# Two-layer conditioned transformer with attention, convolution, spatial gating and gated feed-forward

A Trainium2 kernel in raw Bass for eight cores, and a series of changes to it. Each change is traced through the code, then its result is given.

The kernel keeps the residual `xT` and the normalised `hT` in SBUF, for sample columns and two prompt blocks. Layer 0 mixes by attention plus a short convolution, layer 1 by a spatial gate, and each layer ends in `ffn_pass`, which streams up-slabs through `S[1]` and `S[0]` and down-weights through two buffers. Each call to `P.add` appends an operation to one engine's stream and records dependencies on earlier operations that touched overlapping boxes, so the order in which Python emits the calls fixes which value each read sees. `bank()` hands out the PSUM banks of its current list, at first all eight, in rotation and skips those in `held`. Norms, projections and convolutions are cut into small closures in `side`, `nq`, `fill`, `ng` and `fq`, which are popped between other work.

## The inputs

The reference program's inputs, by name, type and shape, before any split over the cores:

~~~text
x_prompt: float32 [16, 256, 1024]
x_sample: float32 [4, 2048, 1024]
cache_k: float32 [4, 1, 512, 2, 64]
cache_v: float32 [4, 1, 512, 2, 64]
c: float32 [4, 1024]
c_ctx: float32 [1024]
ada_w: float32 [2, 1024, 6144]
ada_b: float32 [2, 6144]
norm_mix_g: float32 [2, 1024]
norm_ffn_g: float32 [2, 1024]
w_in_even: float32 [1, 1024, 2304]
q_norm_g: float32 [1, 64]
k_norm_g: float32 [1, 64]
sink_logit: float32 [1, 8]
short_conv_w: float32 [1, 3, 512]
w_out_even: float32 [1, 1024, 1024]
w_in_odd: float32 [1, 1024, 2048]
gmlp_norm_g: float32 [1, 1024]
w_spatial: float32 [1, 8, 128, 128]
b_spatial: float32 [1, 8, 128]
w_out_odd: float32 [1, 1024, 1024]
w_up: float32 [2, 1024, 5632]
ffn_conv_w: float32 [2, 3, 5632]
w_down: float32 [2, 2816, 1024]
~~~

## The kernel

This version passes the check below. Parts that the changes do not touch are left out, as marked.

~~~python
import math
from collections import deque
from contextlib import ExitStack
import numpy as np
import concourse.bass as bass
import concourse.mybir as mybir
from concourse.bass_utils import run_bass_kernel_spmd
F32 = mybir.dt.float32
BF16 = mybir.dt.bfloat16
U8 = mybir.dt.uint8
AF = mybir.ActivationFunctionType
ALU = mybir.AluOpType
ENGINES = ("pe", "act", "dve", "pool", "sp")
class Acc:
    __slots__ = ("ap", "parts")
    def __init__(self, ap, parts):
        self.ap = ap
        self.parts = parts
    def sub(self, ap):
        return Acc(ap, self.parts)
class T:
    def __init__(self, handle, name, shape, lo=None, hi=None, psum=False):
# ... lines 23 to 52 left out
    def whole(self):
        return self[tuple(slice(None) for _ in self.shape)]
def dram(ap):
    return Acc(ap, [])
def _overlap(b1, b2):
    for (l1, h1), (l2, h2) in zip(b1, b2):
        if h1 <= l2 or h2 <= l1:
            return False
    return True
def _covers(b1, b2):
    for (l1, h1), (l2, h2) in zip(b1, b2):
        if l1 > l2 or h1 < h2:
            return False
    return True
class Op:
    __slots__ = ("idx", "eng", "emit", "deps", "is_dma", "sig", "sem", "semval", "waits")
    def __init__(self, idx, eng, emit, is_dma):
        self.idx = idx
        self.eng = eng
        self.emit = emit
        self.deps = set()
        self.is_dma = is_dma
        self.sig = False
        self.sem = None
        self.semval = None
        self.waits = None
class Prog:
    def __init__(self, nc):
        self.nc = nc
        self.ops = []
        self.final_dmas = []
        self.tiles = []
# ... lines 85 to 96 left out
    def _inherit(self, t):
        for o in t.alias:
# ... lines 99 to 113 left out
            t.seen[o.name] = o.last
    def add(self, eng, emit, reads=(), writes=(), is_dma=False, after=()):
        op = Op(len(self.ops), eng, emit, is_dma)
        self.ops.append(op)
        for a in after:
            op.deps.add(a.idx)
        rd, wr = [], []
        for a in reads:
            for (t, box) in a.parts:
                (wr if t.psum else rd).append((t, box))
        for a in writes:
            wr.extend(a.parts)
        for (t, _) in rd + wr:
            self._inherit(t)
        for (t, b) in rd:
            for (box, oi, isw) in t.ents:
                if isw and _overlap(box, b):
                    op.deps.add(oi)
            t.ents.append((b, op.idx, False))
        for (t, b) in wr:
            keep = []
            for ent in t.ents:
                box, oi, isw = ent
                if oi == op.idx:
                    keep.append(ent)
                    continue
                if _overlap(box, b):
                    op.deps.add(oi)
                    if _covers(b, box):
                        continue
                keep.append(ent)
            keep.append((b, op.idx, True))
            t.ents = keep
        for (t, _) in rd + wr:
            t.last = op.idx
        op.deps.discard(op.idx)
        return op
    def mm(self, out, lhsT, rhs, start=True, stop=True, **kw):
        return self.add("pe", lambda e: e.matmul(out.ap, lhsT.ap, rhs.ap, start=start, stop=stop, **kw),
                        reads=[lhsT, rhs], writes=[out])
    def transpose(self, out, in_, ident):
        return self.add("pe", lambda e: e.transpose(out.ap, in_.ap, ident.ap),
                        reads=[in_, ident], writes=[out])
    def act(self, out, in_, func, bias=None, scale=None, accum_out=None):
        reads = [in_]
        kw = {}
        if bias is not None:
            if isinstance(bias, Acc):
                reads.append(bias)
                kw["bias"] = bias.ap
            else:
                kw["bias"] = bias
        if scale is not None:
            if isinstance(scale, Acc):
                reads.append(scale)
                kw["scale"] = scale.ap
            else:
                kw["scale"] = scale
        writes = [out]
        if accum_out is not None:
            writes.append(accum_out)
            kw["accum_out"] = accum_out.ap
        return self.add("act", lambda e: e.activation(out.ap, in_.ap, func, **kw), reads=reads, writes=writes)
    def tt(self, eng, out, in0, in1, op):
        return self.add(eng, lambda e: e.tensor_tensor(out.ap, in0.ap, in1.ap, op), reads=[in0, in1], writes=[out])
# ... lines 179 to 190 left out
    def stt(self, eng, out, in0, scalar, in1, op0, op1):
        reads = [in0, in1]
        sc = scalar
        if isinstance(scalar, Acc):
            reads.append(scalar)
            sc = scalar.ap
        return self.add(eng, lambda e: e.scalar_tensor_tensor(out.ap, in0.ap, sc, in1.ap, op0, op1),
                        reads=reads, writes=[out])
    def copy(self, eng, out, in_):
        if eng == "act":
            return self.add(eng, lambda e: e.copy(out.ap, in_.ap), reads=[in_], writes=[out])
        return self.add(eng, lambda e: e.tensor_copy(out.ap, in_.ap), reads=[in_], writes=[out])
    def recip(self, out, in_):
        return self.add("dve", lambda e: e.reciprocal(out.ap, in_.ap), reads=[in_], writes=[out])
    def memset(self, eng, out, val):
        return self.add(eng, lambda e: e.memset(out.ap, val), writes=[out])
    def dma(self, q, out, in_, final=False, after=()):
        op = self.add(q, lambda e: e.dma_start(out.ap, in_.ap), reads=[in_], writes=[out], is_dma=True, after=after)
        if final:
            self.final_dmas.append(op)
        return op
    def lower(self, sems):
# ... lines 213 to 216 left out
        waited = {e: {} for e in ENGINES}
        waited_dma = {e: set() for e in ENGINES}
        for op in ops:
            need_c = {}
            need_d = []
            for d in op.deps:
                p = ops[d]
                if p.is_dma:
                    if d not in waited_dma[op.eng]:
                        need_d.append(d)
                else:
# ... lines 228 to 291 left out
        def _(e):
            prog.emit_engine("sp", e)
        @block.tensor
        def _(e):
            prog.emit_engine("pe", e)
        @block.scalar
        def _(e):
            prog.emit_engine("act", e)
        @block.vector
        def _(e):
            prog.emit_engine("dve", e)
        @block.gpsimd
        def _(e):
            prog.emit_engine("pool", e)
D = 1024
KC = 8
EPS = 1e-6
DFF = 2816
NFC = 22
NS_IN = 1281
NPR = 256
XW = 1672
C_SA = 1
C_SB = 771
C_P = 1158
PST = 257
USABLE = 212800
class Tok:
    def __init__(self, name, c0, n, cond, pair=False, hc0=None):
        self.name = name
        self.c0 = c0
        self.n = n
        self.cond = cond
        self.pair = pair
        self.hc0 = c0 if hc0 is None else hc0
def cols(t, k, tok, base=None):
    c0 = tok.c0 if base is None else base
    if tok.pair:
        acc = t[:, k, c0:c0 + PST + NPR]
        v = t.h[:, k, c0:c0 + 2 * PST].rearrange("p (a c) -> p a c", a=2)[:, :, 0:NPR]
        return acc.sub(v)
    return t[:, k, c0:c0 + tok.n]
def flat(t, tok):
    acc = t[:, 0:tok.n]
    if tok.pair:
        return acc.sub(t.h[:, 0:2 * NPR].rearrange("p (a c) -> p a c", a=2))
    return acc
def slab_cols(s):
    j0 = 4 * s
    j1 = min(j0 + 4, NFC)
    return j0, j1
def build():
    nc = bass.Bass("TRN2", target_bir_lowering=False)
    def din(name, shape):
        return nc.dram_tensor(name, list(shape), F32, kind="ExternalInput")
    def dout(name, shape):
        return nc.dram_tensor(name, list(shape), F32, kind="ExternalOutput")
# ... lines 349 to 375 left out
    P = Prog(nc)
    es = ExitStack()
    with es:
        arena = es.enter_context(nc.sbuf_tensor("arena", [128, USABLE], U8))
        base = 16512
        sems = {}
        for e in ("pe", "act", "dve", "pool"):
            sems[e] = es.enter_context(nc.semaphore("s_" + e))
        for e, n in (("sp", 16), ("pool", 12)):
            sems["dma_" + e] = [es.enter_context(nc.semaphore(f"d_{e}{i}")) for i in range(n)]
        ps_all = es.enter_context(nc.psum_tensor("ps_b", [128, 8, 512], F32))
        banks = [T(ps_all[:, i, :], f"ps_b{i}", [128, 512], psum=True) for i in range(8)]
        bank_rr = [0]
        pool_banks = [list(range(8))]
        held = set()
        def bank(hold=False):
            ids = pool_banks[0]
            while True:
                i = ids[bank_rr[0] % len(ids)]
                bank_rr[0] += 1
                if i not in held:
                    break
            if hold:
                held.add(i)
            return banks[i]
        def release(b):
            held.discard(banks.index(b))
        def use_banks(ids):
            pool_banks[0] = list(ids)
        cur = [0]
        def al(name, shape, dt=F32):
            size = 4 if dt is F32 else 2
            for s_ in shape[1:]:
                size *= s_
            t = P.place(name, shape, dt, base, cur[0], USABLE)
            cur[0] += -(-size // 32) * 32
            return t
        xT = al("xT", [128, KC, XW])
        hT = al("hT", [128, KC, XW], BF16)
# ... lines 415 to 426 left out
        SL = cur[0]
        PB = SL + 49152
        class View:
            def __init__(self, t, off, shape):
# ... lines 431 to 436 left out
                ap = t.h[:, off:off + n]
                if len(shape) == 2:
                    ap = ap.rearrange("p (a b) -> p a b", a=shape[0])
                elif len(shape) == 3:
                    ap = ap.rearrange("p (a b c) -> p a b c", a=shape[0], b=shape[1])
                self.ap = ap
                self.n = n
            def __getitem__(self, idx):
                return self.t[:, self.off:self.off + self.n].sub(self.ap[idx])
# ... lines 446 to 451 left out
        SMALL_N = o_
        def sl(name, shape, off, dt=BF16):
            return P.place(name, shape, dt, base, SL + off, PB)
        def pb(name, shape, off, dt=F32):
            return P.place(name, shape, dt, base, PB + off, USABLE)
# ... lines 457 to 464 left out
        S = [sl("S0", [128, KC, 1024], 0), sl("S1", [128, KC, 1024], 16384), sl("S2", [128, KC, 1024], 32768)]
        ada_f = [pb(f"ada_f{i}", [128, 2, KC, 512], 16384 * i, BF16) for i in range(2)]
        mixT = pb("mixT", [128, KC, XW], 0, BF16)
        KT = pb("KT", [128, 1804], 26752, BF16)
# ... lines 469 to 484 left out
        PT = [pb(f"PT{i}", [128, 2, 512], 52896 + 2048 * i, BF16) for i in range(4)]
        ON = [pb(f"ON{i}", [128, 4, 2, 64], 61088 + 1024 * i, BF16) for i in range(2)]
# ... lines 487 to 493 left out
        n1_tm = [sl(f"n1_tm{i}", [128, 384], 41984 + 1536 * i, F32) for i in range(4)]
        uT = pb("uT", [128, KC, XW], 0, BF16)
        gvn = pb("gvn", [128, D], 26752)
        bsp = pb("bsp", [128, 8, 128], 30848)
# ... lines 498 to 502 left out
        sqg = pb("sqg", [128, KC, 385], 59520, BF16)
        rsg = [pb(f"rsg{i}", [128, 385], 65696 + 1568 * i) for i in range(3)]
        tmg = [pb(f"tmg{i}", [128, 385], 70400 + 1568 * i) for i in range(4)]
        act1 = pb("act1", [128, NFC, 772], 0, BF16)
        tf1 = [pb(f"tf1_{i}", [128, 456], 33984 + 1824 * i) for i in range(6)]
        wdn1 = [pb(f"wdn1_{i}", [128, NFC, 256], 45056 + 11264 * i, BF16) for i in range(2)]
        SA0 = Tok("sa0", C_SA, 384, 0)
        SA1 = Tok("sa1", C_SA + 384, 384, 0)
        SB = Tok("sb", C_SB, 385, 0)
        PP = Tok("p", C_P, 512, 1, pair=True)
        P0 = Tok("p0", C_P, NPR, 1)
        P1 = Tok("p1", C_P + PST, NPR, 1)
        SX = Tok("sx", 0, 129, 0)
        def mod_ap(l, m, k, j):
            return modv[:, l, m * KC + k:m * KC + k + 1, j]
        def ada_half(l, m, hf, wt, b):
            for fc in range(4):
                for k in range(KC):
                    P.mm(b[:, 2 * fc:2 * fc + 2], wt(k, fc), scb[:, k, :], start=(k == 0), stop=(k == KC - 1))
            c0 = m * KC + 4 * hf
            for j in range(2):
                src = b[:, 0:8].sub(b.h[:, 0:8].rearrange("p (c j) -> p c j", j=2)[:, :, j])
                P.tt("dve", modv[:, l, c0:c0 + 4, j], src, sv["adab"][:, l, c0:c0 + 4], ALU.add)
        def ada_gmod(l, which):
            gt = sv["gmix"] if which == 0 else sv["gffn"]
            for j in range(2):
                sc = modv[:, l, (1 + 3 * which) * KC:(2 + 3 * which) * KC, j]
                P.stt("dve", gmod[:, l, which, :, j], sc, 1.0, gt[:, l, :], ALU.add, ALU.mult)
        def nrm_sq(src, tok, sq):
            n = tok.n
            P.act(sq[:, :, 0:n], src[:, :, tok.c0:tok.c0 + n], AF.Square)
        def nrm_mm(tok, sq, b):
            n = tok.n
            for k in range(KC):
                P.mm(b[:, 0:n], ones_bf[:, :], sq[:, k, 0:n], start=(k == 0), stop=(k == KC - 1))
        def nrm_rs(tok, b, rs):
            n = tok.n
            P.act(rs[:, 0:n], b[:, 0:n], AF.Ln, bias=epst[:, 0:1], scale=1.0 / D)
            P.act(rs[:, 0:n], rs[:, 0:n], AF.Exp, scale=-0.5)
        def nrm_ab(l, which, tok, src, dst, rs, tms, hbase=None, light=False):
            n = tok.n
            j = tok.cond
            h0 = tok.c0 if hbase is None else hbase
            def a(k):
                eng = "pool" if light or k % 2 == 1 else "dve"
                P.tt(eng, tms[k % len(tms)][:, 0:n], src[:, k, tok.c0:tok.c0 + n], rs[:, 0:n], ALU.mult)
            def b(k):
                tm = tms[k % len(tms)]
                h_ = dst[:, k, h0:h0 + n]
                g_ = gmod[:, l, which, k:k + 1, j]
                s_ = mod_ap(l, 3 * which, k, j)
                if light or k % 2 == 0:
                    P.act(h_, tm[:, 0:n], AF.Identity, bias=s_, scale=g_)
                else:
                    P.ts("dve", h_, tm[:, 0:n], g_, s_, ALU.mult, ALU.add)
            out = [lambda: a(0), lambda: a(1)]
            for k in range(2, KC):
                out.append(lambda k=k: (a(k), b(k - 2)))
            return out + [lambda: b(KC - 2), lambda: b(KC - 1)]
        def norm_list(l, which, toks, src, dst, sq, rss, tms, hbases=None, light=False, joint=False):
            items = []
            bs = {}
            def mm_(i):
                bs[i] = bank(hold=True)
                nrm_mm(toks[i], sq, bs[i])
            def rs_(i):
                nrm_rs(toks[i], bs[i], rss[i])
                release(bs[i])
            for i, tok in enumerate(toks):
                items.append(lambda i=i: nrm_sq(src, toks[i], sq))
                if joint:
                    items.append(lambda i=i: (mm_(i), rs_(i)))
                else:
                    items.append(lambda i=i: mm_(i))
            if not joint:
                items.append(lambda: [rs_(i) for i in range(len(toks))])
            for i, tok in enumerate(toks):
                items += nrm_ab(l, which, tok, src, dst, rss[i], tms, None if hbases is None else hbases[i], light)
            return items
        def dup(dst, src):
            P.copy("pool", hT[:, :, dst:dst + 1], hT[:, :, src:src + 1])
        def oproj(slab, srcT, tok, o, l, gate_m, b, kn=KC):
            n = tok.n
            for k in range(KC):
                P.mm(flat(b, tok), slab[:, k, o * 128:(o + 1) * 128], cols(srcT, k, tok), start=(k == 0), stop=(k == KC - 1))
            P.stt("dve", cols(xT, o, tok), flat(b, tok), mod_ap(l, gate_m, o, tok.cond), cols(xT, o, tok), ALU.mult, ALU.add)
# ... lines 589 to 618 left out
        side = deque()
        def run_side(n):
            for _ in range(n):
                if side:
                    side.popleft()()
        first = norm_list(0, 0, [SA0], xT, hT, sq0, [rs0[0]], tm0)
        for f in first[0:3]:
            f()
        for (m, wt) in ((1, ada_f[0]), (0, ada_f[1])):
            for hf in range(2):
                ada_half(0, m, hf, lambda k, fc, wt=wt, hf=hf: wt[:, hf, k, fc * 128:(fc + 1) * 128], bank())
        ada_gmod(0, 0)
        for f in first[3:]:
            f()
        P.memset("dve", mixT[:, :, 1156:1158], 0.0)
        P.memset("pool", V1.whole(), 1.0)
        P.memset("pool", Vc.whole(), 1.0)
        qk_pending = deque()
        qk_it = [0]
        def qk_main(src, tok, c, t0):
            it = qk_it[0] % 2
            qk_it[0] += 1
            n = tok.n
            bz = bank(hold=t0 is None)
            for k in range(KC):
                P.mm(flat(bz, tok), w_qkv[:, k, c * 128:(c + 1) * 128], cols(src, k, tok), start=(k == 0), stop=(k == KC - 1))
            P.act(qk_sq[it][:, 0:n], bz[:, 0:n], AF.Square)
            gc = 0 if c < 4 else 1
            if t0 is not None:
                P.copy("act", qk_zb[it][:, 0:n], bz[:, 0:n])
                P.stt("dve", qk_t2[it][:, 0:n], bz[:, 0:n], qkg[:, gc:gc + 1], cosT[:, t0:t0 + n], ALU.mult, ALU.mult)
            qk_pending.append((it, tok, c, t0, bz))
        def qk_rest():
            if not qk_pending:
                return
            it, tok, c, t0, bz = qk_pending.popleft()
            n = tok.n
            gc = 0 if c < 4 else 1
            b2 = bank()
            P.mm(b2[:, 0:n], bones_bf[:, :], qk_sq[it][:, 0:n])
            rs = qk_rs[it]
            P.act(rs[:, 0:n], b2[:, 0:n], AF.Ln, bias=epst[:, 0:1], scale=1.0 / 64)
            P.act(rs[:, 0:n], rs[:, 0:n], AF.Exp, scale=-0.5)
            if t0 is not None:
                b3 = bank()
                P.mm(b3[:, 0:n], rmat_bf[:, :], qk_zb[it][:, 0:n])
                P.stt("dve", qk_t3[it][:, 0:n], b3[:, 0:n], qkg[:, 2 + gc:3 + gc], sinT[:, t0:t0 + n], ALU.mult, ALU.mult)
                P.tt("dve", qk_t2[it][:, 0:n], qk_t2[it][:, 0:n], qk_t3[it][:, 0:n], ALU.add)
                if c < 4:
                    dst = cols(mixT, c, tok)
                elif tok is SX:
                    dst = KT[:, XW:XW + n]
                else:
                    dst = KT[:, tok.c0:tok.c0 + n]
                P.tt("pool", dst, qk_t2[it][:, 0:n], rs[:, 0:n], ALU.mult)
            else:
                release(bz)
                if c < 4:
                    P.stt("dve", cols(mixT, c, tok), flat(bz, tok), qkg[:, gc:gc + 1], flat(rs, tok), ALU.mult, ALU.mult)
                else:
                    P.stt("dve", knf[:, 0:n], bz[:, 0:n], qkg[:, gc:gc + 1], rs[:, 0:n], ALU.mult, ALU.mult)
                    kv = KT[:, C_P:C_P + PST + NPR].sub(
                        KT.h[:, C_P:C_P + 2 * PST].rearrange("p (a c) -> p a c", a=2)[:, :, 0:NPR])
                    P.copy("pool", kv, flat(knf, tok))
                    P.dma("sp", dram(d_nk.ap()), knf.whole(), final=True)
        def v_unit(src, c0, nt, vb, pblk=None):
            bz = bank()
            for k in range(KC):
                P.mm(bz[0:nt, 0:128], src[:, k, c0:c0 + nt], w_qkv[:, k, 640:768], start=(k == 0), stop=(k == KC - 1))
            bv = bz[0:nt, 0:128].sub(bz.h[0:nt, 0:128].rearrange("p (h d) -> p h d", h=2))
            P.copy("act", V1[0:nt, vb, :, 0:64], bv)
            if pblk is not None:
                P.copy("dve", vst[0:nt, pblk, :], bz[0:nt, 0:128])
        cv_it = [0]
        WIN = [(1, 384), (385, 384), (771, 450), (1221, 450)]
        def conv_parts(j, wi):
            c0, n = WIN[wi]
            wt = w_cj[j if j < 3 else 1]
            it = cv_it[0] % 2
            cv_it[0] += 1
            m_, a_ = cv_m[it], cv_a[it]
            def mm3(bi):
                b = bank()
                for k in range(KC):
                    P.mm(b[:, 0:n + 2], wt[:, k, bi * 128:(bi + 1) * 128], hT[:, k, c0 - 1:c0 + n + 1],
                         start=(k == 0), stop=(k == KC - 1))
                return b
            scw = sv["scw"]
            def p0():
                b = mm3(2)
                P.copy("act", m_[:, 0:n + 2], b[:, 0:n + 2])
            def p1():
                b = mm3(1)
                P.tt("dve", m_[:, 0:n + 2], b[:, 0:n + 2], m_[:, 0:n + 2], ALU.mult)
            def p2():
                b = mm3(0)
                P.act(a_[:, 0:n], m_[:, 1:n + 1], AF.Identity, scale=scw[:, j, 1:2])
                P.stt("dve", a_[:, 0:n], m_[:, 0:n], scw[:, j, 0:1], a_[:, 0:n], ALU.mult, ALU.add)
                P.stt("dve", a_[:, 0:n], m_[:, 2:n + 2], scw[:, j, 2:3], a_[:, 0:n], ALU.mult, ALU.add)
                P.tt("dve", mixT[:, 4 + j, c0:c0 + n], b[:, 1:n + 1], a_[:, 0:n], ALU.mult)
            return [p0, p1, p2]
        def step(q, cv=None, ns=2):
            parts = deque(conv_parts(*cv)) if cv is not None else deque()
            if parts:
                parts.popleft()()
            if q is not None:
                qk_main(*q)
            if parts:
                parts.popleft()()
            run_side(ns)
            if len(qk_pending) > 1 or (q is None and qk_pending):
                qk_rest()
            if parts:
                parts.popleft()()
        ada_ld = deque([(0, m, hf) for m in (2, 3, 4, 5) for hf in range(2)] + [(1, m, hf) for m in range(6) for hf in range(2)])
        ada_in = {}
        def ada_issue(buf):
            if ada_ld and buf.name not in ada_in:
                l, m, hf = ada_ld.popleft()
                P.dma("pool", buf.whole(), dram(ada_src[:, l, m, hf]))
                ada_in[buf.name] = (l, m, hf, buf)
        def ada_use(buf, b):
            if buf.name in ada_in:
                l, m, hf, bf = ada_in.pop(buf.name)
                ada_half(l, m, hf, lambda k, fc: bf[:, k, fc * 128:(fc + 1) * 128], b)
                if hf == 1 and m in (1, 4):
                    ada_gmod(l, 0 if m == 1 else 1)
        side.extend(norm_list(0, 0, [SA1], xT, hT, sq0, [rs0[1]], tm0))
        side.append(lambda: dup(770, 768))
        for c in (4, 0, 1, 2, 3):
            step((hT, SA0, c, 0))
        for b_ in range(3):
            v_unit(hT, 1 + 128 * b_, 128, b_)
            run_side(1)
        run_side(99)
        side.extend(norm_list(0, 0, [SB], xT, hT, sq0, [rs0[0]], tm0))
        side.append(lambda: dup(769, 771))
        side.extend(norm_list(0, 0, [SX], x_sx, h_sx, sq0, [rs0[1]], tm0))
        side.append(lambda: P.copy("pool", hT[:, :, 1156:1157], h_sx[:, :, 1:2]))
        step((hT, SA1, 4, 384))
        step((hT, SA1, 0, 384), (0, 0), 3)
        step((hT, SA1, 1, 384))
        step((hT, SA1, 2, 384), (1, 0), 3)
        step((hT, SA1, 3, 384))
        for b_ in range(3):
            v_unit(hT, 385 + 128 * b_, 128, 3 + b_)
            run_side(1)
        step(None, (2, 0), 4)
        run_side(99)
        ada_issue(ada_b)
        side.extend(norm_list(0, 0, [P0, P1], xT, hT, sq0, rs0, tm0))
        step((hT, SB, 4, 768), (0, 1))
        step((hT, SB, 0, 768))
        step((hT, SB, 1, 768), (1, 1))
        step((hT, SB, 2, 768))
        step((hT, SB, 3, 768), (2, 1))
        ada_use(ada_b, bank())
        ada_issue(ada_b)
        step((h_sx, SX, 4, 1152))
        for b_ in range(3):
            v_unit(hT, 771 + 128 * b_, 128, 6 + b_)
            run_side(2)
        v_unit(h_sx, 0, 128, 9)
        v_unit(h_sx, 128, 1, 10)
        run_side(99)
        step((hT, PP, 4, None), (1, 2))
        step((hT, PP, 0, None), (1, 3))
        P.dma("pool", w_cj[1].whole(), dram(cnv_src[:, 3]))
        step((hT, PP, 1, None), (0, 2))
        ada_use(ada_b, bank())
        ada_issue(ada_b)
        step((hT, PP, 2, None), (0, 3))
        step((hT, PP, 3, None))
        for pb_ in range(4):
            v_unit(hT, (C_P if pb_ < 2 else C_P + PST) + 128 * (pb_ % 2), 128, 11 + pb_, pb_)
        qk_rest()
        P.dma("sp", dram(d_nv.ap()), vst.whole(), final=True)
        P.dma("pool", KcT.whole(), dram(d_ck.ap()))
        for h in range(2):
# ... lines 798 to 801 left out
        P.act(srow[0:1, :, :, 64], sv["sink"][0:1, :, :], AF.Exp)
        step(None, (2, 2))
        step(None, (2, 3))
        use_banks([7])
        def kcol(kb):
            return 1 + 128 * kb if kb < 6 else (771 + 128 * (kb - 6) if kb < 9 else XW + 128 * (kb - 9))
        units = []
        it = 0
        for qb in range(10):
# ... lines 811 to 817 left out
            for ki, e_ in enumerate(kbs):
                units.append((it, kcol(qb) if qb < 9 else 1155, qn, 1 if qb == 9 else 128, ki, len(kbs)) + e_)
            it += 1
        for ps_ in range(2):
# ... lines 822 to 826 left out
        def at_S(i):
            it_, q0, qn, qw, ki, nk, kt, kc0, vt, vb, kn, mk = units[i]
            sp_ = 2 * (i % 2)
            for h in range(2):
                hs = slice(h * 64, (h + 1) * 64)
                Sb = banks[sp_ + h]
                so = Sb[0:kn, 0:4 * qn].sub(Sb.h[0:kn, 0:4 * qn].rearrange("p (a c) -> p a c", a=4))
                P.mm(so, kt[hs, kc0:kc0 + kn], mixT[hs, 0:4, q0:q0 + qn])
# ... lines 835 to 843 left out
        def at_PV(i):
            it_, q0, qn, qw, ki, nk, kt, kc0, vt, vb, kn, mk = units[i]
            pt = PT[i % 4]
            for h in range(2):
                O = banks[4 + (2 * it_ + h) % 3]
# ... lines 849 to 855 left out
            if ki == nk - 1:
                dn, on = den[it_ % 2], ON[it_ % 2]
                for h in range(2):
                    O = banks[4 + (2 * it_ + h) % 3]
# ... lines 860 to 878 left out
        for wi in range(4):
            fill.extend(conv_parts(3, wi))
        def op_items(slab, srcT, tok, l):
            return [lambda o=o: oproj(slab, srcT, tok, o, l, 2, bank()) for o in range(KC)]
        def nf_items(tok, rs):
            return norm_list(0, 1, [tok], xT, hT, sq0, [rs], tm0, joint=True)
# ... lines 885 to 887 left out
        def ready_sa0():
            fill.extend(op_items(S_woe, mixT, SA0, 0))
            fill.extend(nf_items(SA0, rs0[0]))
        def ready_sa1():
            fill.extend(op_items(S_woe, mixT, SA1, 0))
            fill.extend(nf_items(SA1, rs0[1]))
            fill.append(lambda: dup(770, 768))
        def ready_sb():
            fill.extend(op_items(S_woe, mixT, SB, 0))
        add_after = {last_of[2]: ready_sa0, last_of[5]: ready_sa1, last_of[9]: ready_sb}
        wup_src = d_wup.ap()
        def wup_issue(l, s, slot):
            j0, j1 = slab_cols(s)
            w = 256 * (j1 - j0)
            P.dma("pool", slot[:, :, 0:w], dram(wup_src[:, l, 8192 * s:8192 * s + 8 * w].rearrange("p (k c) -> p k c", k=KC)))
        NU = len(units)
# ... lines 904 to 932 left out
        while sbn:
            sbn.popleft()()
        dup(769, 771)
        ffn_it = [0]
        fcw = sv["fcw"]
        def ffn_unit(l, j, slab, jj, wv, c0, n, act, off, tf, pend):
            bg = bank()
            for k in range(KC):
                P.mm(bg[:, 0:n + 2], slab[:, k, jj * 128:(jj + 1) * 128], hT[:, k, c0 - 1:c0 + n + 1],
                     start=(k == 0), stop=(k == KC - 1))
            bv = bank()
            for k in range(KC):
                P.mm(bv[:, 0:n + 2], slab[:, k, wv + jj * 128:wv + (jj + 1) * 128], hT[:, k, c0 - 1:c0 + n + 1],
                     start=(k == 0), stop=(k == KC - 1))
            it_ = ffn_it[0] % 3
# ... lines 948 to 957 left out
        def ffn_rest(pend):
            if pend:
                tg_, tv_, n, act, j, off = pend.pop()
                P.act(tg_[:, 0:n], tg_[:, 0:n], AF.Silu)
                P.tt("pool", act[:, j, off:off + n], tg_[:, 0:n], tv_[:, 0:n], ALU.mult)
        wdn_src = d_wdn.ap().rearrange("p l s (k c) -> p l s k c", k=NFC)
        def ffn_pass(l, wins, act, tf, wdn, down, first_outer, nxt, hook, down_hook):
            pend = []
            for s in range(6):
                j0, j1 = slab_cols(s)
                slab = S[(s + 1) % 2]
                wv = 128 * (j1 - j0)
                order = [(jj, wi) for jj in range(j1 - j0) for wi in range(2)]
                if s == 0 and first_outer:
                    order = [(jj, wi) for wi in range(2) for jj in range(j1 - j0)]
                for ui, (jj, wi) in enumerate(order):
                    c0, n, off = wins[wi]
                    ffn_unit(l, j0 + jj, slab, jj, wv, c0, n, act, off, tf, pend)
                    if ui == 0:
                        if s < 5:
                            wup_issue(l, s + 1, S[s % 2])
                        if s == 3:
                            for w_ in range(2):
                                P.dma("pool", wdn[w_].whole(), dram(wdn_src[:, l, w_]))
                    hook(s, ui)
            ffn_rest(pend)
            for s in range(4):
                wb = wdn[s % 2]
                for oo in range(2):
                    o = 2 * s + oo
                    for tok, ac, pr in down:
                        b = bank()
                        for k in range(NFC):
                            if pr:
                                lo, st = ac
                                rhs = act[:, k, lo:lo + st + NPR].sub(
                                    act.h[:, k, lo:lo + 2 * st].rearrange("p (a c) -> p a c", a=2)[:, :, 0:NPR])
                            else:
                                rhs = act[:, k, ac:ac + tok.n]
                            P.mm(flat(b, tok), wb[:, k, oo * 128:(oo + 1) * 128], rhs, start=(k == 0), stop=(k == NFC - 1))
                        P.stt("dve", cols(xT, o, tok), flat(b, tok), mod_ap(l, 5, o, tok.cond), cols(xT, o, tok),
                              ALU.mult, ALU.add)
                        down_hook(o, tok)
                if s < 2:
                    P.dma("pool", wb.whole(), dram(wdn_src[:, l, s + 2]))
                nxt(s)
        fq = deque(norm_list(0, 1, [P0, P1], xT, hT, sq0, rs0, tm0, light=True))
        def hook00(s, ui):
            if fq and not (s == 0 and ui < 1):
                fq.popleft()()
            if ui == 1:
                for buf in (ada_a, ada_b):
                    ada_use(buf, bank())
                    ada_issue(buf)
        def nxt00(s):
            if s < 2:
                wup_issue(0, s, S[1 - s])
        nohook = lambda *a: None
        ffn_pass(0, [(1, 384, 0), (385, 384, 384)], act0, tf0, wdn0, [(SA0, 0, False), (SA1, 384, False)], True,
                 nxt00, hook00, nohook)
        while fq:
            fq.popleft()()
        for buf in (ada_a, ada_b):
            ada_use(buf, bank())
        assert not ada_ld and not ada_in
        fq.extend(norm_list(1, 0, [SA0, SA1], xT, hT, n1_sq, n1_rs, n1_tm, light=True))
        wio_src = d_wio.ap().rearrange("p u (k c) -> p u k c", k=KC)
        def hook01(s, ui):
            if s >= 1 and fq:
                fq.popleft()()
        def nxt01(s):
            if s in (1, 2):
                P.dma("pool", S[2 - s].whole(), dram(wio_src[:, s - 1]))
            elif s == 3:
                P.dma("pool", S[2].whole(), dram(d_woo.ap().rearrange("p (k c) -> p k c", k=KC)))
        SB3 = Tok("sb3", C_SB, 384, 0)
        ffn_pass(0, [(771, 450, 0), (1221, 450, 450)], act0, tf0, wdn0, [(SB3, 0, False), (PP, (C_P - 771, PST), True)],
                 False, nxt01, hook01, nohook)
        assert not fq
        P.dma("sp", gvn.whole(), dram(d_gvn.ap()))
        P.dma("sp", bsp.whole(), dram(d_bsp.ap()))
        P.dma("pool", wst.whole(), dram(d_wst.ap()))
        slabU, slabV, slabO = S[1], S[0], S[2]
        SBU = Tok("sbu", C_SB, 258, 0)
        SBN = Tok("sbn", C_SB, 257, 0)
        def u_group(o, tok):
            b = bank()
            for k in range(KC):
                P.mm(flat(b, tok), slabU[:, k, o * 128:(o + 1) * 128], cols(hT, k, tok), start=(k == 0), stop=(k == KC - 1))
            P.act(cols(uT, o, tok), flat(b, tok), AF.Gelu_apprx_tanh)
        nq = deque(norm_list(1, 0, [SB3, P0, P1], xT, hT, sqg, rsg, tmg))
        for o in range(KC):
            for tok in (SA0, SA1):
                u_group(o, tok)
                for _ in range(1 if o < 4 else 2):
                    if nq:
                        nq.popleft()()
        def g_a(c0, cp):
            gv_, ssq_, vn_ = gv[cp % 2], ssq[cp % 4], vn[cp % 2]
            for half in range(2):
                b = bank()
                for k in range(KC):
                    P.mm(b[:, :], hT[:, k, c0:c0 + 128], slabV[:, k, half * 512:(half + 1) * 512],
                         start=(k == 0), stop=(k == KC - 1))
                P.act(gv_[:, half * 512:(half + 1) * 512], b[:, :], AF.Gelu_apprx_tanh)
            P.memset("pool", ssq_[:, 0:1], 0.0)
            P.act(junk[:, :], gv_[:, :], AF.Square, accum_out=ssq_[:, 0:1])
            P.ts("pool", ssq_[:, 0:1], ssq_[:, 0:1], 1.0 / D, EPS, ALU.mult, ALU.add)
            P.tt("pool", ssq_[:, 1:2], ssq_[:, 0:1], nhalf[:, 0:1], ALU.pow)
            P.stt("dve", vn_[:, :], gv_[:, :], ssq_[:, 1:2], gvn[:, :], ALU.mult, ALU.mult)
        def g_b(c0, m, cp):
            vn_ = vn[cp % 2]
            for gh in range(2):
                b = bank()
                for gg in range(4):
                    g = gh * 4 + gg
                    P.mm(b[:, gg * 128:gg * 128 + m], vn_[:, g * 128:(g + 1) * 128], wst[:, g, 0:m])
                tt_ = tg[2 * (cp % 2) + gh]
                tview = tt_[:, :].sub(tt_.h[:, :].rearrange("p (a c) -> p a c", a=4)[:, :, 0:m])
                P.tt("dve", tview, b[:, :].sub(b.h[:, :].rearrange("p (a c) -> p a c", a=4)[:, :, 0:m]),
                     bsp[:, gh * 4:gh * 4 + 4, 0:m], ALU.add)
                uv = uT[:, gh * 4:gh * 4 + 4, c0:c0 + m]
                P.tt("pool", uv, uv, tview, ALU.mult)
        chunks = [(kcol(cb), 2 if cb == 8 else 128) for cb in range(9)]
        chunks += [(C_P, 128), (C_P + 128, 128), (C_P + PST, 128), (C_P + PST + 128, 128)]
        fill.extend([lambda o=o, tok=tok: u_group(o, tok) for o in range(KC) for tok in (SBU, PP)])
        fill.append(lambda: wup_issue(1, 0, S[1]))
        ng = deque()
        def n2_list(toks, rss, hbases, light=False):
            return norm_list(1, 1, toks, xT, hT, sqg, rss, tmg, hbases, light)
        gready = {3: lambda: fill.extend(op_items(slabO, uT, SA0, 1)),
                  6: lambda: (fill.extend(op_items(slabO, uT, SA1, 1)),
                              fill.append(lambda: ng.extend(n2_list([SA0, SA1], rsg[0:2], [C_SA, 385])
                                                            + [lambda: dup(770, 768)]))),
                  9: lambda: fill.extend(op_items(slabO, uT, SBU, 1))}
        per = [4] * 11 + [3, 3, 3]
        u_left = [len(fill)]
        for i in range(len(chunks) + 1):
            if i < len(chunks):
                g_a(chunks[i][0], i)
            for _ in range(per[i]):
                if nq:
                    for _ in range(2):
                        if nq:
                            nq.popleft()()
                elif fill:
                    fill.popleft()()
                    u_left[0] -= 1
                if ng:
                    ng.popleft()()
            assert i < 7 or u_left[0] <= 0
            if i > 0:
                g_b(chunks[i - 1][0], chunks[i - 1][1], i - 1)
            if i in gready:
                gready[i]()
        while fill:
            fill.popleft()()
            if ng:
                ng.popleft()()
        ng.extend(n2_list([SBN], [rsg[2]], [C_SB]) + [lambda: dup(769, 771)])
        po = deque(op_items(slabO, uT, PP, 1))
        while po:
            po.popleft()()
            for _ in range(2):
                if ng:
                    ng.popleft()()
        while ng:
            ng.popleft()()
        for cz in (1028, 1285, 1542):
            P.memset("pool", hT[:, :, cz:cz + 1], 0.0)
        fq.extend(n2_list([P0, P1], rsg[0:2], [1029, 1286], light=True))
        def hook10(s, ui):
            if fq and not (s == 0 and ui < 1):
                fq.popleft()()
        def nxt10(s):
            if s < 2:
                wup_issue(1, s, S[1 - s])
        def store(o, tok):
            if tok is PP:
                P.dma("sp", dram(d_yp.ap()[:, o, :].rearrange("p (a c) -> p a c", a=2)), cols(xT, o, tok), final=True)
            else:
                t0 = {"sa0": 0, "sa1": 384, "sbo": 768}[tok.name]
                P.dma("sp", dram(d_ys.ap()[:, o, t0:t0 + tok.n]), cols(xT, o, tok), final=True)
        ffn_pass(1, [(1, 384, 0), (385, 384, 384)], act1, tf1, wdn1, [(SA0, 0, False), (SA1, 384, False)], True,
                 nxt10, hook10, store)
        while fq:
            fq.popleft()()
        SBO = Tok("sbo", C_SB, 256, 0)
        ffn_pass(1, [(771, 386, 0), (1157, 385, 386)], act1, tf1, wdn1, [(SBO, 0, False), (PP, (1029 - 771, PST), True)],
                 False, lambda ph: None, nohook, store)
        P.lower(sems)
        run_prog(nc, P)
    return nc, P
_CACHE = {}
def _consts():
# ... lines 1153 to 1165 left out
    masks = np.stack([np.tile(m_prev, (1, 4)), np.tile(m_next, (1, 4))], axis=1)
    return np.ascontiguousarray(cst), np.ascontiguousarray(masks)
def _rope_tables(pos):
# ... lines 1169 to 1173 left out
    ca = col[None, :] * inv[:, None]
    ang = np.zeros((64, len(pos)), np.float64)
    for d in range(64):
        f = d % 16
# ... lines 1178 to 1180 left out
def _fm(x):
    n = x.shape[0]
    return np.ascontiguousarray(x.T.reshape(KC, 128, n).transpose(1, 0, 2))
def _slab(w, kc):
    return np.ascontiguousarray(w.reshape(kc, 128, w.shape[1]).transpose(1, 0, 2))
def kernel(x_prompt, x_sample, cache_k, cache_v, c, c_ctx, ada_w, ada_b, norm_mix_g, norm_ffn_g,
# ... lines 1187 to 1190 left out
    c, c_ctx, ada_w, ada_b = f(c), f(c_ctx), f(ada_w), f(ada_b)
    if "nc" not in _CACHE:
        _CACHE["nc"] = build()
    nc, _ = _CACHE["nc"]
    cst, masks = _consts()
    def fm(v, nchunk):
        return np.ascontiguousarray(f(v).reshape(nchunk, 128).T)
# ... lines 1198 to 1219 left out
    def swap(g):
        return g.reshape(2, 2, 16)[:, ::-1].reshape(64)
    qg, kg = f(q_norm_g)[0], f(k_norm_g)[0]
    qkg = np.stack([np.tile(v, 2) for v in (qg, kg, swap(qg), swap(kg))], axis=1)
# ... lines 1224 to 1233 left out
    def variant(mirror):
        tap = [2, 1, 0] if mirror else [0, 1, 2]
        scw = scw_n[tap].reshape(3, 4, 128).transpose(2, 1, 0)
        fcw = fcw_n[:, tap].reshape(2, 3, 44, 128).transpose(3, 0, 2, 1)
        w = wsp[:, ::-1, ::-1] if mirror else wsp
        w_sT = np.ascontiguousarray(w.transpose(2, 0, 1))
        b = bspn[:, ::-1] if mirror else bspn
        bsp = np.ascontiguousarray(np.broadcast_to(b[None], (128, 8, 128)))
        return scw, fcw, {"w_sT": w_sT, "bsp": bsp}
# ... lines 1243 to 1291 left out
~~~

## The check

Each version is built for the chip and then run in the instruction-level simulator with its race detector on. The run must end, and the outputs must be finite and agree with the reference within bounds. A version can fail by a data race (a PSUM bank conflict among them), a semaphore race, a deadlock, NaN or inf, wrong values, a read of memory that it has not written, or a refusal by the build. The simulator fills memory that was never written with NaN and refuses most reads of bytes that still belong to an earlier tile.

## Change 1, to the kernel above

~~~diff
--- before.py
+++ after.py
@@ -387,19 +387,11 @@
         banks = [T(ps_all[:, i, :], f"ps_b{i}", [128, 512], psum=True) for i in range(8)]
         bank_rr = [0]
         pool_banks = [list(range(8))]
-        held = set()
-        def bank(hold=False):
+        def bank():
             ids = pool_banks[0]
-            while True:
-                i = ids[bank_rr[0] % len(ids)]
-                bank_rr[0] += 1
-                if i not in held:
-                    break
-            if hold:
-                held.add(i)
+            i = ids[bank_rr[0] % len(ids)]
+            bank_rr[0] += 1
             return banks[i]
-        def release(b):
-            held.discard(banks.index(b))
         def use_banks(ids):
             pool_banks[0] = list(ids)
         cur = [0]
@@ -563,11 +555,10 @@
             items = []
             bs = {}
             def mm_(i):
-                bs[i] = bank(hold=True)
+                bs[i] = bank()
                 nrm_mm(toks[i], sq, bs[i])
             def rs_(i):
                 nrm_rs(toks[i], bs[i], rss[i])
-                release(bs[i])
             for i, tok in enumerate(toks):
                 items.append(lambda i=i: nrm_sq(src, toks[i], sq))
                 if joint:
@@ -639,7 +630,7 @@
             it = qk_it[0] % 2
             qk_it[0] += 1
             n = tok.n
-            bz = bank(hold=t0 is None)
+            bz = bank()
             for k in range(KC):
                 P.mm(flat(bz, tok), w_qkv[:, k, c * 128:(c + 1) * 128], cols(src, k, tok), start=(k == 0), stop=(k == KC - 1))
             P.act(qk_sq[it][:, 0:n], bz[:, 0:n], AF.Square)
@@ -672,7 +663,6 @@
                     dst = KT[:, tok.c0:tok.c0 + n]
                 P.tt("pool", dst, qk_t2[it][:, 0:n], rs[:, 0:n], ALU.mult)
             else:
-                release(bz)
                 if c < 4:
                     P.stt("dve", cols(mixT, c, tok), flat(bz, tok), qkg[:, gc:gc + 1], flat(rs, tok), ALU.mult, ALU.mult)
                 else:
@@ -1049,9 +1039,8 @@
         for o in range(KC):
             for tok in (SA0, SA1):
                 u_group(o, tok)
-                for _ in range(1 if o < 4 else 2):
-                    if nq:
-                        nq.popleft()()
+                if nq:
+                    nq.popleft()()
         def g_a(c0, cp):
             gv_, ssq_, vn_ = gv[cp % 2], ssq[cp % 4], vn[cp % 2]
             for half in range(2):
@@ -1086,12 +1075,10 @@
         def n2_list(toks, rss, hbases, light=False):
             return norm_list(1, 1, toks, xT, hT, sqg, rss, tmg, hbases, light)
         gready = {3: lambda: fill.extend(op_items(slabO, uT, SA0, 1)),
-                  6: lambda: (fill.extend(op_items(slabO, uT, SA1, 1)),
-                              fill.append(lambda: ng.extend(n2_list([SA0, SA1], rsg[0:2], [C_SA, 385])
-                                                            + [lambda: dup(770, 768)]))),
-                  9: lambda: fill.extend(op_items(slabO, uT, SBU, 1))}
-        per = [4] * 11 + [3, 3, 3]
-        u_left = [len(fill)]
+                  6: lambda: fill.extend(op_items(slabO, uT, SA1, 1)),
+                  9: lambda: (fill.extend(op_items(slabO, uT, SBU, 1)),
+                              ng.extend(n2_list([SA0, SA1], rsg[0:2], [C_SA, 385]) + [lambda: dup(770, 768)]))}
+        per = [3, 3, 3, 3, 4, 4, 4, 4, 3, 3, 3, 3, 3, 3]
         for i in range(len(chunks) + 1):
             if i < len(chunks):
                 g_a(chunks[i][0], i)
@@ -1102,10 +1089,8 @@
                             nq.popleft()()
                 elif fill:
                     fill.popleft()()
-                    u_left[0] -= 1
                 if ng:
                     ng.popleft()()
-            assert i < 7 or u_left[0] <= 0
             if i > 0:
                 g_b(chunks[i - 1][0], chunks[i - 1][1], i - 1)
             if i in gready:
~~~

The change makes `bank()` a plain round robin without `held` or `release`, and reschedules the `nq`, `fill` and `ng` queues around the gating chunks. Two things are to be checked: whether no bank filled by `qk_main` or `mm_` is handed out again before `qk_rest` or `nrm_rs` reads it, and whether all `SA0` and `SA1` `oproj` updates of `xT` precede their second norm's `nrm_sq`.

`step(None, (2, 0), 4)` empties `qk_pending`, and the `P0`, `P1` norm is queued. In the step with `(0, 1)`, counting from r, `p0`, `qk_main` and `p1` take r to r+2, `mm_(0)` takes r+3, `p2` r+4. In `step((hT, SB, 0, 768))`, `qk_main` takes r+5, `mm_(1)` r+6, `qk_rest` r+7 and r+8. In the step with `(1, 1)`, `p0` takes r+9, `qk_main` r+10, and `p1` r+11, which is r+3 modulo 8.

That `mm3(1)` opens with `start=(k == 0)` and overwrites 386 columns, including the 256 sums of `P0`. Only afterwards does `run_side(2)` pop the item with `rs_(0)`. Its `AF.Ln` reads signed convolution projections instead of sums of squares, and the negative ones give NaN.

At the second place, 34 slots through i = 9, less 11 for `nq`, emit 17 `fill` entries and six `SA0` updates. At i = 10 `nrm_sq` of `SA1` follows one of eight updates. That fault is in layer 1, so layer 0's logarithm is met first.

Verdict: it produces NaN or inf.

Result: the version produced NaN or inf.

~~~text
NonfiniteError: dt.float32@ps_b_set:[[4096, 128], [1, 256]]_acted has 16156 nan elements, 49.30419921875%
~~~

## Change 2, to the kernel above

~~~diff
--- before.py
+++ after.py
@@ -730,6 +730,10 @@
                 qk_rest()
             if parts:
                 parts.popleft()()
+        def v_units(src, c0, vb, n, ns):
+            for b_ in range(n):
+                v_unit(src, c0 + 128 * b_, 128, vb + b_)
+                run_side(ns)
         ada_ld = deque([(0, m, hf) for m in (2, 3, 4, 5) for hf in range(2)] + [(1, m, hf) for m in range(6) for hf in range(2)])
         ada_in = {}
         def ada_issue(buf):
@@ -743,13 +747,14 @@
                 ada_half(l, m, hf, lambda k, fc: bf[:, k, fc * 128:(fc + 1) * 128], b)
                 if hf == 1 and m in (1, 4):
                     ada_gmod(l, 0 if m == 1 else 1)
+        step((hT, SA0, 4, 0))
+        step((hT, SA0, 0, 0))
         side.extend(norm_list(0, 0, [SA1], xT, hT, sq0, [rs0[1]], tm0))
         side.append(lambda: dup(770, 768))
-        for c in (4, 0, 1, 2, 3):
+        for c in (1, 2, 3):
             step((hT, SA0, c, 0))
-        for b_ in range(3):
-            v_unit(hT, 1 + 128 * b_, 128, b_)
-            run_side(1)
+        v_units(hT, 1, 0, 3, 1)
+        step(None, (0, 0), 3)
         run_side(99)
         side.extend(norm_list(0, 0, [SB], xT, hT, sq0, [rs0[0]], tm0))
         side.append(lambda: dup(769, 771))
~~~

The change runs two `SA0` steps before queuing the `SA1` norm, wraps three `v_unit` calls in `v_units`, and adds a `(0, 0)` convolution step before `run_side(99)`. Two things are to be checked: whether every `hT` column that the added step's `mm3` reads is already written, and whether `mixT[:, 4, 1:385]` holds results from complete `hT` data when `oproj` reads it.

`WIN[0]` is `(1, 384)`, and `mm3` reads `hT[:, k, c0 - 1:c0 + n + 1]`, columns 0 to 385, for all eight `k`. Column 385 is the first column of `SA1`, and up to this step only `b(0)` to `b(7)` of its norm write it. The `SA1` list is `nrm_sq`, `mm_`, the `rs_` item, ten items of `nrm_ab`, then `dup`.

The first two steps run while that list is not yet queued. Steps 1, 2 and 3 pop two items each, up to `(a(2), b(0))`. `v_units` pops three more, ending at `(a(5), b(3))`. `step(None, (0, 0), 3)` emits `p0` before its `run_side(3)`, so `mm3(2)` at k = 4 reads column 385 although `b(4)` is still queued. Nothing has written that element.

At the second place, `step((hT, SA1, 0, 384), (0, 0), 3)` remains after `run_side(99)`. It recomputes `mixT[:, 4, 1:385]` from complete columns before `oproj`, so that place holds. The earlier matmul has already read unwritten memory.

Verdict: it reads memory that it has not written, or goes out of bounds.

Result: the version read memory that it had not written, or went out of bounds.

~~~text
RuntimeError: Attempt to read data for sbuf tensor hT_44 (id: 8) accessed memory that's partially uninitialized
~~~

## Change 3, to the kernel above

~~~diff
--- before.py
+++ after.py
@@ -1010,8 +1010,8 @@
                     ada_use(buf, bank())
                     ada_issue(buf)
         def nxt00(s):
-            if s < 2:
-                wup_issue(0, s, S[1 - s])
+            if s in (1, 2):
+                wup_issue(0, s - 1, S[2 - s])
         nohook = lambda *a: None
         ffn_pass(0, [(1, 384, 0), (385, 384, 384)], act0, tf0, wdn0, [(SA0, 0, False), (SA1, 384, False)], True,
                  nxt00, hook00, nohook)
@@ -1127,11 +1127,12 @@
             P.memset("pool", hT[:, :, cz:cz + 1], 0.0)
         fq.extend(n2_list([P0, P1], rsg[0:2], [1029, 1286], light=True))
         def hook10(s, ui):
-            if fq and not (s == 0 and ui < 1):
-                fq.popleft()()
+            for _ in range(1 + ui % 2):
+                if fq and not (s == 0 and ui < 1):
+                    fq.popleft()()
         def nxt10(s):
-            if s < 2:
-                wup_issue(1, s, S[1 - s])
+            if s in (1, 2):
+                wup_issue(1, s - 1, S[2 - s])
         def store(o, tok):
             if tok is PP:
                 P.dma("sp", dram(d_yp.ap()[:, o, :].rearrange("p (a c) -> p a c", a=2)), cols(xT, o, tok), final=True)
~~~

The change issues the `nxt00` and `nxt10` weight prefetches one down-projection step later and lets `hook10` pop two `fq` items on odd units. Two things are to be checked: whether `S[1]` and `S[0]` hold the slabs that the following `ffn_pass` reads, and whether the norm's last uses of `sqg` and `rsg` are emitted before the overlapping `wdn1` buffers are loaded.

`ffn_pass` takes `slab = S[(s + 1) % 2]`, so the next pass reads `S[1]` for slab 0 and `S[0]` for slab 1. `wup_issue(0, s - 1, S[2 - s])` gives slab 0 to `S[1]` at s = 1 and slab 1 to `S[0]` at s = 2. Both fall inside the four-step down loop, after the up loop's last reads of `S[1]` (slab 4) and `S[0]` (slab 5), and `P.add` makes each load depend on those reads. Both precede the next pass. `nxt10` does the same with layer 1, so the slabs are right.

`fq` has 25 items: five up to the `rs_` item, then ten per token. `hook10` pops one item on even units and two on odd ones: 11 in s = 0, where unit 0 is skipped, 12 in s = 1, and the last two by unit 1 of s = 2. `wdn1_1` spans offsets 56320 to 67584 and covers `sqg`, `rsg[0]` and part of `rsg[1]`. Its load is emitted at `if s == 3:`, after the norm has ended, so every use comes first.

Verdict: it passes the check.

Result: the version passed the check.
